# A change to a kernel

A Trainium2 kernel in raw Bass. Each change is traced through the code before it is run; then its result is given, and at the end why.

## The inputs

From the reference program:

~~~python
D_MODEL = 1024
BATCH = 1
SEQ = 1024
DEPTH = 1
DEC_BATCH = 8
DEC_SEQ = 8
PAST_LEN = 8192
PAGE_SIZE = 128
D_MIX = D_MODEL
RG_WIDTH = D_MIX // 2
RG_HEADS = 8
RG_HEAD_DIM = RG_WIDTH // RG_HEADS
CONV_WIDTH = 4
RG_C = 8.0
GLA_WIDTH = D_MIX - RG_WIDTH
GLA_HEADS = 4
GLA_DV = GLA_WIDTH // GLA_HEADS
GLA_DK = GLA_DV // 2
GLA_KEY_WIDTH = GLA_HEADS * GLA_DK
GLA_GATE_RANK = 16
GLA_GATE_NORMALIZER = 16.0
GLA_CHUNK = 32
D_FF = 2816
N_MEM = 256
XA_HEADS = 4
XA_HEAD_DIM = D_MODEL // XA_HEADS
EPS = 1e-6
OFF_RG_X = 0
OFF_RG_Y = OFF_RG_X + RG_WIDTH
OFF_Q = OFF_RG_Y + RG_WIDTH
OFF_K = OFF_Q + GLA_KEY_WIDTH
OFF_V = OFF_K + GLA_KEY_WIDTH
OFF_G = OFF_V + GLA_WIDTH
OFF_A = OFF_G + GLA_WIDTH
D_IN = OFF_A + GLA_GATE_RANK
kernel_name = "hymba_rglru_gla_macaron_memxattn_step"
~~~

The reference program's inputs, by name, type and shape:

~~~text
x_prompt: float32 [1, 1024, 1024]
x_sample: float32 [8, 8, 1024]
cache_mem_k: float32 [8, 256, 4, 256]
cache_mem_v: float32 [8, 256, 4, 256]
state_conv: float32 [8, 3, 512]
state_rglru: float32 [8, 512]
state_gla: float32 [8, 4, 64, 128]
mem_prompt: float32 [1, 256, 1024]
ffn1_norm: float32 [1024]
ffn1_w_gate: float32 [1024, 2816]
ffn1_w_up: float32 [1024, 2816]
ffn1_w_down: float32 [2816, 1024]
mix_norm: float32 [1024]
w_in: float32 [1024, 2576]
conv_w: float32 [4, 512]
conv_b: float32 [512]
rg_w_a: float32 [8, 64, 64]
rg_b_a: float32 [8, 64]
rg_w_x: float32 [8, 64, 64]
rg_b_x: float32 [8, 64]
rg_lambda: float32 [512]
rg_out_norm: float32 [512]
gla_w_a2: float32 [16, 256]
gla_b_a2: float32 [256]
gla_out_norm: float32 [128]
w_out: float32 [1024, 1024]
xattn_norm: float32 [1024]
mem_norm: float32 [1024]
w_cq: float32 [1024, 1024]
w_ck: float32 [1024, 1024]
w_cv: float32 [1024, 1024]
w_co: float32 [1024, 1024]
ffn2_norm: float32 [1024]
ffn2_w_gate: float32 [1024, 2816]
ffn2_w_up: float32 [1024, 2816]
ffn2_w_down: float32 [2816, 1024]
final_norm: float32 [1024]
~~~

## The kernel

This version passes the check below. Parts that the changes do not touch are left out, as marked.

~~~python
from contextlib import ExitStack
import concourse.bass as bass
from concourse import mybir
P = 128
D = 1024
KT = D // P
FF = 2816
FT = FF // P
SEQ, NSEQ, TS = 1024, 8, 8
SAMPLE = NSEQ * TS
TOK = SEQ + SAMPLE
MEM = 256
HEADS = 4
RANK = 16
# ... lines 15 to 17 left out
NS = [384, 384, 320]
NMAX = 384
# ... lines 20 to 35 left out
ITS = FT // 2
FFN_TILES = 6 * ITS
STAGE_TILES = {"rg": (0, 8), "gla": (8, 12), "out": (20, 8), "memk": (28, 8), "memv": (36, 8), "cq": (44, 8), "co": (52, 8)}
STAGES = [("rg", 0), ("gla", 0), ("rg", 1), ("out", 0), ("gla", 1), ("rg", 2), ("out", 1), ("gla", 2),
          ("memk", 0), ("memv", 0), ("out", 2), ("cq", 0), ("co", 0), ("cq", 1), ("co", 1), ("cq", 2), ("co", 2)]
FIRST = {}
_t = 0
for _s in STAGES:
    FIRST[_s] = _t
# ... lines 45 to 50 stand in the diff
    def __init__(self, kind, n, groups, rows, N, outs):
        self.kind, self.n, self.groups, self.rows, self.N, self.outs = kind, n, groups, rows, N, outs
        self.T = (N + P - 1) // P
NORMS = {}
AFTER_XA = [("xan", 1), ("xan", 2), ("ffn2", 0)]
def _norm(kind, n):
# ... lines 57 to 67 left out
    before = list(NORMS.values())
# ... lines 69 to 77 left out
TURN = {}
# ... lines 79 to 162 left out
def program(nc, a, out):
# ... lines 164 to 166 left out
    with ctx:
        def at(name, shape, offset, dtype=F32):
            offset = (offset + 31) // 32 * 32
            size = 4
            for s in shape[1:]:
                size *= s
            assert offset + size <= end, (name, offset + size - end)
            return nc.alloc_sbuf_tensor_at(name, shape, dtype, offset=offset), offset + size
        x, o = at("x", [P, KT, TOK], base)
        sq, o = at("sq", [P, 4, NMAX], o)
        cst, o = at("cst", [P, NC_A], o)
        vec, o = at("vec", [P, NV], o)
# ... lines 179 to 189 stand in the diff
            a_hi[n], o = at(f"a_hi{n}", [P, KT, NS[n]], o, F32R)
            a_lo[n], o = at(f"a_lo{n}", [P, KT, NS[n]], o, F32R)
        h_hi, h_lo = [None] * 2, [None] * 2
        frow, _ = at("frow", [P, 4, TOK], o)
# ... lines 194 to 197 left out
        sq_b, _ = at("sq_b", [P, 4, NMAX], o - 4 * 2 * NMAX)
# ... lines 199 to 203 left out
        S, _ = at("S", [P, 8, 2, P], hole_hi)
        qm, q = at("qm", [P, 2, KT, SAMPLE], hole_hi)
        pt0, _ = at("pt0", [P, 2 * HEADS, P], q)
        cmix, q = at("cmix", [P, NCONST - NC_A], hole_lo)
        pt1, _ = at("pt1", [P, 2 * HEADS, P], q)
# ... lines 209 to 213 left out
        pr, _ = at("pr", [P, 2, HEADS, MEM], hole_raw)
        assert q <= operands
        o = operands
        xn_hi, o = at("xn_hi", [P, KT, NMAX], o, F32R)
        xn_lo, o2 = at("xn_lo", [P, KT, NMAX], o, F32R)
# ... lines 219 to 221 left out
        s0_b, _ = at("s0_b", [P, 2, 2, P], q)
        I, _ = at("I", [P, 4, NMAX], o + 4 * 4 * NMAX)
        o = o2
        mo_lo, o2 = at("mo_lo", [P, KT, NMAX], o, F32R)
        s0_a, _ = at("s0_a", [P, NSEQ - 2, 2, P], o)
        Z, q = at("Z", [P, 2, NMAX], o)
        E_, _ = at("E_", [P, 2, NMAX], q)
        T_, _ = at("T_", [P, 4, NMAX], o + 4 * 4 * NMAX)
        osb, _ = at("osb", [P, 4, NMAX], o + 4 * 4 * NMAX)
        qa, _ = at("qa", [P, KT, NMAX], o)
# ... lines 232 to 237 left out
        memx, _ = at("memx", [P, KT, MEM], o2)
# ... lines 239 to 243 left out
        w_al_hi, o = at("w_al_hi", [P, KT, RANK], o, F32R)
# ... lines 245 to 254 left out
        R, o = at("R", [P, 4, NMAX], o)
# ... lines 256 to 266 left out
        def sem(name):
            return ctx.enter_context(nc.semaphore(name))
        raw_in = [sem(f"raw_in{k}") for k in range(6)]
        x_in = [sem(f"x_in{n}") for n in range(3)]
        const_in, mix_in, mem_in, state_in, s0_in = [sem(k) for k in ("const_in", "mix_in", "mem_in", "state_in", "s0_in")]
# ... lines 272 to 277 stand in the diff
        squared, summed, sq_used = sem("squared"), sem("summed"), sem("sq_used")
        scaled, normed = sem("scaled"), sem("normed")
        bank_full = [sem(f"bank_full{b}") for b in range(8)]
        bank_free = [sem(f"bank_free{b}") for b in range(8)]
        dve_chain, act_chain = sem("dve_chain"), sem("act_chain")
        lam_done, wal_done = sem("lam_done"), sem("wal_done")
        taps_in, taps_out = sem("taps_in"), sem("taps_out")
        conv_done, mult_ready, rg_out = sem("conv_done"), sem("mult_ready"), sem("rg_out")
        decay_done, root_mult, y_done = sem("decay_done"), sem("root_mult"), sem("y_done")
        soft_done, eneg_done, edb_done, silug_done = [sem(k) for k in ("soft_done", "eneg_done", "edb_done", "silug_done")]
        b_out, db_out, qk_out = sem("b_out"), sem("db_out"), sem("qk_out")
        max_done, pr_done, ohi_done = sem("max_done"), sem("pr_done"), sem("ohi_done")
        qm_done, ss_done, sv_done = sem("qm_done"), sem("ss_done"), sem("sv_done")
# ... lines 291 to 293 left out
        def fill_wait(eng, *key):
            b, used, _ = TURN[key]
            if used:
                eng.wait_ge(bank_free[b], used)
        def full_wait(eng, *key):
            b, _, filled = TURN[key]
# ... lines 300 to 304 left out
        def read_wait(eng, *key):
            b, used, _ = TURN[key]
# ... lines 307 to 318 left out
        GATE_UP_STEPS = 6 * ITS
        DOWNS = 3 * KT * ITS
        def wait_source(eng, kind, n):
            if kind == "ffn1":
                eng.wait_ge(x_in[n], 16)
            elif kind == "mix":
                eng.wait_ge(x_added, DOWNS - 3 * KT + KT * (n + 1))
# ... lines 326 to 335 left out
            elif kind == "ffn2":
                eng.wait_ge(evicted, FIRST["co", n] + 8)
            elif kind == "fin":
                eng.wait_ge(x_added, 2 * DOWNS - 3 * KT + KT * (n + 1))
        def squares(kind, q):
            return sq_b if kind == "fin" and q else sq
        def rows_apart(kind, n):
            return kind in ("ffn1", "fin") or kind == "ffn2" and n > 0
        @block.sync
        def _(sp):
            def load_x(n):
                sp.dma_start(x[:, :, tokens(n)], a["x"].rearrange("(k p) t -> p k t", p=P)[:, :, tokens(n)]).then_inc(x_in[n], 16)
# ... lines 348 to 368 stand in the diff
                        sp.wait_ge(ss_done, i - 2)
                    elif i - 3 == NSEQ - 1:
                        full_wait(sp, "sc", 2, 2, 1)
                    else:
# ... lines 373 to 381 stand in the diff
                    sp.dma_start(cmix[:, :], a["consts"][:, NC_A:NCONST]).then_inc(mix_in, 16)
                    sp.dma_start(bd[:, :, :], a["gates"]).then_inc(mix_in, 16)
                    sp.dma_start(w_a2[:, :], a["w_a2"]).then_inc(mix_in, 16)
                    sp.dma_start(h0[:, :, :], a["h0"]).then_inc(mix_in, 16)
                    sp.dma_start(R[:, 0, 0:KT * RANK], a["w_alow"]).then_inc(mix_in, 16)
                    sp.dma_start(taps_s[:, :, :, :], a["conv0"]).then_inc(state_in, 16)
                if t == FIRST["co", 2] + 6:
# ... lines 389 to 396 stand in the diff
                    read_wait(sp, "kv", 2, 1, 3)
                    sp.dma_start(out["s_s"][:, 0:NSEQ - 2], s0_a[:, :, :, :]).then_inc(states_stored, 16)
                    sp.dma_start(out["s_s"][:, NSEQ - 2:NSEQ], s0_b[:, :, :, :]).then_inc(states_stored, 16)
                    sp.dma_start(out["s_p"], S[:, (SEQ // CH) % 8, :, :]).then_inc(states_stored, 16)
                if t == FIRST["out", 2] + 3:
                    sp.wait_ge(evicted, FIRST["memv", 0] + 8)
                    sp.dma_start(out["mem_k"], kmem[:, :, :]).then_inc(stored, 16)
                    sp.dma_start(out["mem_v"], vmem[:, :, :]).then_inc(stored, 16)
# ... lines 405 to 413 stand in the diff
                    if h == 0:
                        sp.wait_ge(normed, p.out0 + 1)
                    else:
                        read_wait(sp, "rb", "fin", n, 0)
                    sp.dma_start(out["y"].rearrange("(k p) t -> p k t", p=P)[:, 4 * h:4 * h + 4, tokens(n)], yb[:, 4 * h:4 * h + 4, tokens(n)])\
                      .then_inc(y_stored, 16)
            sp.wait_ge(y_stored, 16 * 6)
        @block.gpsimd
        def _(pool):
            def low(slot_, count):
# ... lines 424 to 434 stand in the diff
            pool.wait_ge(evicted, FIRST["rg", 2] + 4)
# ... lines 436 to 444 stand in the diff
            def link(ins):
                chain[0] += 1
                ins.then_inc(act_chain, 1)
                act.wait_ge(act_chain, chain[0])
            def prep(slot_, uses):
                act.wait_ge(raw_in[slot_], 16 * uses)
                nc.scalar.activation(w_hi_sb[:, slot_, :], raw[:, slot_, :], ACT.Copy).then_inc(w_hi, 1)
            mix_uses = MIX_TILES // RING
# ... lines 453 to 463 stand in the diff
                    if q == 0:
                        wait_source(act, kind, n)
                        before = [k for k, v in NORMS.items() if v.index == p.index - 1]
                        if before and not rows_apart(*before[0]):
                            act.wait_ge(normed, p.out0)
                    if kind == "fin":
                        act.wait_ge(sq_used, p.sq0 + q - 1)
                        act.wait_ge(hid_done, 2 * GATE_UP_STEPS)
                    elif p.sq0 + q:
                        act.wait_ge(sq_used, p.sq0 + q)
                    nc.scalar.activation(squares(kind, q)[:, :, 0:p.N], norm_source(kind, n, q), ACT.Square).then_inc(squared, 1)
            def norm_root(kind, n):
                p = NORMS[kind, n]
                act.wait_ge(sq_used, p.sq0 + p.quads)
                m = p.groups * p.T
                if p.index >= 2:
                    act.wait_ge(scaled, p.index - 1)
                ins = nc.scalar.activation(st[:, p.index % 2, 0, 0:m], bank("st", kind, n)[:, 0:m], ACT.Sqrt, bias=vec[:, V_EPS:V_EPS + 1],
                                           scale=1.0 / (P * p.rows))
                release(ins, "st", kind, n)
            def norm(kind, n):
                norm_squares(kind, n)
                norm_root(kind, n)
            def ffn(f):
                kinds = (("ffn1", "mix"), ("ffn2", "fin"))[f]
                def step(q0, s, first):
                    _, n = ffn_step(first, s)
                    act.wait_ge(gu_done, f * GATE_UP_STEPS + q0 + s + 1)
                    if f or not first or s >= 2:
                        act.wait_ge(h_done, f * GATE_UP_STEPS + q0 + s - 1)
                    N = NS[n]
                    nc.scalar.activation(sil[:, s % 2, 0:N], ps[:, 4 + 2 * (s % 2), 0:N], ACT.Silu).then_inc(silu_done, 1)
                def body(it, first, last):
                    q0 = 6 * it
                    if first:
                        if f == 0:
# ... lines 500 to 507 stand in the diff
                        norm_root(kinds[0], 1)
                    step(q0, 0, first)
# ... lines 510 to 541 stand in the diff
                    body(it, False, False)
                body(ITS - 1, False, True)
            act.wait_ge(const_in, 32)
            ffn(0)
# ... lines 546 to 557 stand in the diff
                N = NS[n]
                if j in (4, 5):
                    if j == 4:
                        act.wait_ge(wal_done, 2)
# ... lines 562 to 596 left out
            def gla_gate(n):
                N = NS[n]
                act.wait_ge(evicted, FIRST["gla", n] + 12)
# ... lines 600 to 617 left out
            def states():
                act.wait_ge(rg_out, 3)
                act.wait_ge(taps_out, 2)
                act.dma_start(memx[:, :, :], a["mem"].rearrange("(k p) t -> p k t", p=P)).then_inc(mem_in, 16)
# ... lines 622 to 624 left out
                act.dma_start(out["conv_p"], taps_p[:, :, :]).then_inc(stored, 16)
                act.dma_start(out["conv_s"], taps_s[:, :, :, :]).then_inc(stored, 16)
# ... lines 627 to 633 stand in the diff
                        rg_act(n, j)
                    if j == 4:
# ... lines 636 to 639 left out
                    if j == 8 and n < 2:
                        norm_squares("mix", n + 1, (1,))
                if n < 2:
                    norm_root("mix", n + 1)
                gla_keys(n, 0)
                if n == 2:
                    states()
# ... lines 647 to 699 stand in the diff
                act.wait_ge(max_done, i + 1)
                if i >= 2:
                    full_wait(act, "pt", (i - 2) // TT, (i - 2) % TT, 1)
                for h in range(HEADS):
                    ins = nc.scalar.activation(pr[0:w, i % 2, h, :], bank("sc", n, t, h // 2)[0:w, (h % 2) * MEM:(h % 2 + 1) * MEM], ACT.Exp,
# ... lines 705 to 714 left out
            def out_hi(n, t):
                w = P if NPROMPT[n] > t * P else SAMPLE
                if w == P:
                    for q in range(2):
                        full_wait(act, "pv", n, t, q)
                        nc.scalar.activation(mo_hi[:, 4 * q:4 * q + 4, t * P:t * P + P],
                                             bank("pv", n, t, q)[:, :].rearrange("p (a i) -> p a i", a=4), ACT.Copy).then_inc(ohi_done, 1)
                    return
                for q in range(2):
                    full_wait(act, "pv", n, t, q)
                    ins = nc.scalar.activation(pr[0:SAMPLE, (TT * n + t) % 2, 2 * q:2 * q + 2, :],
                                               bank("pv", n, t, q)[0:SAMPLE, :].rearrange("p (a i) -> p a i", a=2), ACT.Copy)
                    release(ins, "pv", n, t, q)
                full_wait(act, "ot", 2)
                nc.scalar.activation(mo_hi[:, :, t * P:t * P + w], bank("ot", 2)[:, 0:8 * w].rearrange("p (a i) -> p a i", a=8), ACT.Copy)\
# ... lines 730 to 742 stand in the diff
                softmax(n, 2)
                probs_copy(n, 1)
                out_hi(n, 0)
# ... lines 746 to 755 stand in the diff
        @block.vector
        def _(dve):
# ... lines 758 to 782 left out
            def norm_rows(kind, n, between=None):
# ... lines 784 to 787 left out
                for half in range(p.groups * p.rows // 4):
                    for r in range(4):
                        row = 4 * half + r
# ... lines 791 to 809 left out
                    src = rowbuf
# ... lines 811 to 814 left out
                    if kind == "rgo":
                        hi, lo = mo_hi[:, 0:4, 0:N], mo_lo[:, 0:4, 0:N]
                    elif kind == "glo":
                        hi, lo = mo_hi[:, 4:8, 0:N], mo_lo[:, 4:8, 0:N]
                    elif kind in ("ffn1", "ffn2"):
                        hi, lo = a_hi[n][:, rows, :], a_lo[n][:, rows, :]
                    else:
                        hi, lo = xn_hi[:, rows, 0:N], xn_lo[:, rows, 0:N]
                    link(nc.vector.tensor_copy(hi, src))
                    nc.vector.tensor_tensor(lo, src, hi.bitcast(F32), ALU.subtract).then_inc(normed, 1)
                    dve.wait_ge(normed, p.out0 + half + 1)
                    if between and half == 0:
                        between()
            def norm_wait_free(kind, n):
                if kind == "mix" and n == 0:
                    dve.wait_ge(gu_done, GATE_UP_STEPS)
                if kind == "mix" and n:
                    dve.wait_ge(tile_done, FIRST["gla", n - 1] + 12)
                if kind == "mem":
                    dve.wait_ge(tile_done, FIRST["gla", 2] + 12)
                if kind == "rgo" and n == 2:
                    dve.wait_ge(states_stored, 16 * 3)
                if kind == "xan":
                    if n == 0:
                        dve.wait_ge(tile_done, FIRST["memv", 0] + 8)
                    else:
                        dve.wait_ge(tile_done, FIRST["cq", n - 1] + 8)
                if kind == "ffn2" and n == 0:
                    dve.wait_ge(tile_done, FIRST["cq", 2] + 8)
            def norm(kind, n):
                norm_head(kind, n)
                norm_wait_free(kind, n)
                norm_rows(kind, n)
            def ffn(f):
                G, X, Q = f * GATE_UP_STEPS, f * DOWNS, 3 * KT
                kinds = (("ffn1", "mix"), ("ffn2", "fin"))[f]
                def body(it, first, last=False):
                    q0 = 6 * it
                    for s in range(6):
# ... lines 854 to 867 left out
                        dve.wait_ge(silu_done, G + q0 + s + 1)
                        if f or not first or s >= 2:
                            dve.wait_ge(hid_done, G + q0 + s - 1)
                        nc.vector.tensor_tensor(hf[:, s % 2, 0:N], sil[:, s % 2, 0:N], ps[:, b + 1, 0:N], ALU.mult).then_inc(h_done, 1)
                        if f or not first:
                            dve.wait_ge(down_done, X + Q * it - Q + KT * (n + 1))
                        dve.wait_ge(h_done, G + q0 + s + 1)
                        nc.vector.tensor_copy(h_hi[ft][:, tokens(n)], hf[:, s % 2, 0:N]).then_inc(hhi_done, 1)
                        dve.wait_ge(hhi_done, G + q0 + s + 1)
                        nc.vector.tensor_tensor(h_lo[ft][:, tokens(n)], hf[:, s % 2, 0:N], h_hi[ft][:, tokens(n)].bitcast(F32), ALU.subtract)\
                          .then_inc(hid_done, 1)
                    for n in range(3):
                        def add(m):
                            d = X + Q * it + KT * n + m
                            dve.wait_ge(down_done, d + 1)
# ... lines 883 to 897 left out
                body(0, True)
                with dve.Fori(1, ITS - 1) as it:
# ... lines 900 to 918 stand in the diff
                    if j < 4:
                        np_ = NPROMPT[n]
                        if n == 2:
                            nc.vector.tensor_copy(xs[:, j, :, 3:3 + TS], ps[:, t % RING, np_:N].rearrange("p (b t) -> p b t", t=TS))
                        ins = nc.vector.tensor_copy(xbuf[:, j, 3:3 + np_], ps[:, t % RING, 0:np_])
# ... lines 924 to 935 left out
            def evict_values(n):
                t = FIRST["gla", n]
                dve.wait_ge(tile_done, t + 4)
# ... lines 939 to 944 left out
            def rg_conv(n):
                np_, N = NPROMPT[n], NS[n]
                dve.wait_ge(evicted, FIRST["rg", n] + 4)
# ... lines 948 to 998 left out
                ins = nc.vector.tensor_copy(al[:, 0:N], bank("low", n)[0:RANK, 0:N])
# ... lines 1000 to 1022 left out
            def gla_scaled(n):
# ... lines 1024 to 1026 left out
                dve.wait_ge(evicted, FIRST["gla", n] + 8)
# ... lines 1028 to 1073 left out
            dve.wait_ge(down_done, DOWNS)
# ... lines 1075 to 1080 left out
            dve.wait_ge(wal_done, 1)
            nc.vector.tensor_tensor(w_al_lo[:, :, :], R[:, 0, 0:KT * RANK].rearrange("p (k r) -> p k r", k=KT),
                                    w_al_hi[:, :, :].bitcast(F32), ALU.subtract).then_inc(wal_done, 1)
# ... lines 1084 to 1092 left out
            link(nc.vector.tensor_scalar(rgc[:, 4, :], vec[:, V_LAM:V_LAM + 4], -1.0, 0.0, ALU.mult, ALU.max))
            link(nc.vector.tensor_tensor(rgc[:, 3, :], rgc[:, 3, :], rgc[:, 4, :], ALU.add))
            link(nc.vector.tensor_scalar(rgc[:, 5, :], rgc[:, 3, :], 8.0, None, ALU.mult))
# ... lines 1096 to 1103 stand in the diff
                    evict("gla", n, j)
                    if n < 2 and j in (5, 10):
                        norm_sum("mix", n + 1, j // 10)
# ... lines 1107 to 1113 left out
                if n < 2:
                    norm_wait_free("mix", n + 1)
# ... lines 1116 to 1118 left out
                    norm_rows("mix", n + 1, first_half_of_tile_1)
# ... lines 1120 to 1135 left out
                else:
# ... lines 1137 to 1140 left out
                    norm_wait_free("mem", 0)
# ... lines 1142 to 1154 left out
                    for j in range(5, 8):
                        evict("memk", 0, j)
                    norm_head("glo", n)
# ... lines 1158 to 1165 stand in the diff
                        ins.then_inc(evicted, 4)
                    norm_sum("xan", 0, 0)
                for j in range(8 if n < 2 else 4):
# ... lines 1169 to 1207 left out
            def sample_queries(lo, hi):
                if lo == 0:
                    dve.wait_ge(evicted, FIRST["cq", 2] + 8)
# ... lines 1211 to 1218 left out
            norm_wait_free("xan", 0)
# ... lines 1220 to 1222 left out
            for n in range(3):
                beside = AFTER_XA[n]
# ... lines 1225 to 1242 left out
                norm_wait_free(*beside)
# ... lines 1244 to 1248 left out
            dve.wait_ge(evicted, MIX_TILES)
# ... lines 1250 to 1255 left out
        def _(pe):
# ... lines 1257 to 1276 left out
            def norm_spread(kind, n):
                p = NORMS[kind, n]
                if kind == "mix" and n:
                    pe.wait_ge(evicted, FIRST["gla", n - 1] + 12)
# ... lines 1281 to 1289 left out
            def norm(kind, n):
                norm_stats(kind, n)
# ... lines 1292 to 1298 stand in the diff
                        ft, n = ffn_step(first, s)
                        if first and s == 0 and f == 0:
                            norm("ffn1", 0)
                        if first and s in (0, 2):
                            norm_stats(kinds[0], n + 1, (0,))
                        if first and ft == 0:
                            pe.wait_ge(normed, NORMS[kinds[0], n].out0 + 1)
                        if n == 0:
                            pe.wait_ge(w_lo, T0 + 6 * it + 2 * ft + 2)
                        if f or not first or s >= 2:
                            pe.wait_ge(h_done, G + 6 * it + s - 1)
                        for u in range(2):
                            w = 2 * ft + u
                            for k in range(KT):
                                if first and ft == 0 and u == 0 and k == 4:
                                    pe.wait_ge(normed, NORMS[kinds[0], n].out0 + 2)
                                c = slice(k * P, k * P + P)
                                ins = split_mm(ps[:, 4 + 2 * (s % 2) + u, 0:NS[n]], w_hi_sb[:, w, c], w_lo_sb[:, w, c],
                                               a_hi[n][:, k, :], a_lo[n][:, k, :], k == 0, k == KT - 1)
                            if u:
                                ins.then_inc(gu_done, 1)
                            if first and s in (0, 2) and u == 0:
                                norm_stats(kinds[0], n + 1, (1,))
                            if first and s in (0, 2) and u:
                                norm_spread(kinds[0], n + 1)
                    pe.wait_ge(w_lo, T0 + 6 * it + 6)
                    for n in range(3):
                        pe.wait_ge(hid_done, G + 6 * it + (2 * n + 2 if first else 3 + n + 1))
                        for m in range(KT):
                            if last and n == 1 and m == 4:
                                pe.wait_ge(h_done, G + GATE_UP_STEPS)
                                norm_stats(kinds[1], 0, (0,))
                            if last and n == 2 and m == 4:
                                norm_spread(kinds[1], 0)
                            if f or not first or KT * n + m >= 4:
                                pe.wait_ge(x_added, X + Q * it + KT * n + m - 3)
                            c = slice(m * P, m * P + P)
                            for ft in range(2):
                                ins = split_mm(ps[:, m % 4, 0:NS[n]], w_hi_sb[:, 4 + ft, c], w_lo_sb[:, 4 + ft, c],
                                               h_hi[ft][:, tokens(n)], h_lo[ft][:, tokens(n)], ft == 0, ft == 1)
                            ins.then_inc(down_done, 1)
                        if last and n == 1:
                            norm_stats(kinds[1], 0, (1,))
                body(0, True)
# ... lines 1343 to 1350 stand in the diff
                    if norm_of and k in (0, 4):
                        pe.wait_ge(normed, NORMS[norm_of].out0 + k // 4 + 1)
                    c = slice(k * P, k * P + P)
                    ins = split_mm(ps[:, k4, 0:N], w_hi_sb[:, k4, c], w_lo_sb[:, k4, c], hi[:, k, 0:N], lo[:, k, 0:N],
                                   k == 0, k == KT - 1)
                ins.then_inc(tile_done, 1)
# ... lines 1357 to 1371 stand in the diff
                        for i in range((N + P - 1) // P):
                            r = slice(i * P, min(N, i * P + P))
                            w = r.stop - r.start
                            nc.tensor.matmul(ps[0:w, i, :], hi[:, k, r], w_hi_sb[:, k4, c], start=(k == 0), stop=False)
                            nc.tensor.matmul(ps[0:w, i, :], lo[:, k, r], w_hi_sb[:, k4, c], start=False, stop=False)
                            ins = nc.tensor.matmul(ps[0:w, i, :], hi[:, k, r], w_lo_sb[:, k4, c], start=False, stop=(k == KT - 1))
                    ins.then_inc(tile_done, 1)
# ... lines 1379 to 1384 left out
            def low_rank(n):
                N = NS[n]
                if n == 0:
                    pe.wait_ge(wal_done, 2)
                fill_wait(pe, "low", n)
# ... lines 1390 to 1393 left out
            def decay_logits(n):
                N = NS[n]
                read_wait(pe, "low", n)
# ... lines 1397 to 1414 left out
                        ins = nc.tensor.matmul(bank("at", n, t, e)[0:w, p * w:p * w + w], qk[rows, 2 + p, cols], qk[rows, p, cols],
                                               start=True, stop=True)
# ... lines 1417 to 1431 left out
            def gla_b(n, t):
# ... lines 1433 to 1448 left out
                for p in range(2):
                    for at_, width, state in parts:
                        last = p == 1 and at_ + width == w
# ... lines 1452 to 1471 left out
            pe.wait_ge(x_added, DOWNS)
            tiles(FIRST["rg", 0], 2, xn_hi, xn_lo, NS[0], ("mix", 0))
            for n in range(3):
                low_rank(n)
                token_tiles(FIRST["gla", n], xn_hi, xn_lo, NS[n])
                decay_logits(n)
                gates(n)
                tiles(FIRST["gla", n] + 4, 1, xn_hi, xn_lo, NS[n])
                if n < 2:
                    norm_stats("mix", n + 1, (0,))
                tiles(FIRST["gla", n] + 8, 1, xn_hi, xn_lo, NS[n])
                if n < 2:
                    norm_stats("mix", n + 1, (1,))
                    norm_spread("mix", n + 1)
                gla_a(n, 0)
                gla_a(n, 1)
                if n == 2:
                    pe.wait_ge(evicted, FIRST["gla", 2] + 12)
                    norm_stats("mem", 0, (0,))
# ... lines 1491 to 1497 stand in the diff
                    norm_stats("rgo", n)
                    gla_b(n, 1)
# ... lines 1500 to 1509 left out
                else:
                    norm_stats("mem", 0, (1,))
                    gla_a(n, 2)
# ... lines 1513 to 1519 stand in the diff
                    gla_sample_kv(0, 4)
                    memk_tile(2)
# ... lines 1522 to 1542 left out
            def scores(n, t):
                i = TT * n + t
                if t == 0:
                    pe.wait_ge(evicted, FIRST["cq", n] + 8)
# ... lines 1547 to 1623 left out
            for n in range(3):
                beside = AFTER_XA[n]
                tiles(FIRST["cq", n], 1, xn_hi, xn_lo, NS[n], ("xan", n))
                norm_stats(*beside, (0,))
                tiles(FIRST["cq", n] + 4, 1, xn_hi, xn_lo, NS[n])
# ... lines 1629 to 1650 left out
                    tiles(FIRST["co", n], 2, mo_hi, mo_lo, NS[n])
                else:
                    tiles(FIRST["co", n], 2, mo_hi, mo_lo, NS[n])
# ... lines 1654 to 1659 left out
def kernel(**inputs):
# ... lines 1661 to 1673 left out
    rg, q, k, v, g, low = np.split(w_in, [1024, 1280, 1536, 2048, 2560], axis=1)
    mix_tiles = np.concatenate([tiles(rg), wide(v), tiles(q), tiles(k), tiles(g), tiles(i["w_out"]), tiles(i["w_ck"]), wide(i["w_cv"]),
# ... lines 1676 to 1733 left out
~~~

## The check

Each version is built for the chip and then run in the instruction-level simulator with its race detector on. The run must end, and the outputs must be finite and agree with the reference within bounds. A version can fail by a data race, a semaphore race, a deadlock, NaN or inf, wrong values, a read of memory that it has not written, or a refusal by the build. The simulator fills memory that was never written with NaN and refuses most reads of bytes that still belong to an earlier tile. The race detector takes semaphore waits and drains, with what follows from them, as order. Queue order serves between TensorE's matmuls and transposes, except in the row-tile case below; on another engine it does not order a compute instruction's write after an earlier compute instruction's read, whatever the distance. It also counts as data races, when nothing orders them, two engines on one PSUM bank and 32-partition quadrant, reads included; two matmuls from different row tiles of one tiling mode into one bank and quadrant; and two Pool instructions in which different Q7 cores both read or both write the same 16 partitions, the cores being counted from each operand's start partition. A wait on an engine's compute instruction covers its earlier compute instructions. Most reads of SBUF or PSUM bytes last written under another tensor's name are refused, padding included.

## Change 1, to the kernel above

~~~diff
--- before.py
+++ after.py
@@ -45,6 +45,9 @@
     _t += STAGE_TILES[_s[0]][1]
 MIX_TILES = _t
 RING = 4
+ROWS = sum(v[1] for v in STAGE_TILES.values())
+STAGED = ROWS // (ITS - 1)
+assert STAGED * (ITS - 1) == ROWS and STAGED == 6
 def ffn_step(first, s):
     return (s % 2, s // 2) if first else (s // 3, s % 3)
 class Norm:
@@ -179,11 +182,14 @@
         rgc, o = at("rgc", [P, 8, 4], o)
         st, o = at("st", [P, 2, 2, 12], o)
         o = (o + 63) // 64 * 64
-        w_hi_sb, o = at("w_hi_sb", [P, 6, 1024], o, F32R)
-        ffn_lo = o
-        w_lo_sb, o = at("w_lo_sb", [P, 6, 1024], o, F32R)
-        raw, o = at("raw", [P, 6, 1024], o)
-        operands = o
+        w_sb, ffn_end = at("w_sb", [P, 2, 6, 1024], o, F32R)
+        w_raw, _ = at("w_raw", [P, 2, 6, 1024], o)
+        w_hi_sb, w_lo_sb, raw = w_sb[:, 0], w_sb[:, 1], w_raw[:, 1]
+        ffn_lo = o + 6 * 4096
+        st_w, _ = at("st_w", [P, 3, 2, 1024], ffn_end, F32R)
+        st_raw, operands = at("st_raw", [P, 3, 2, 1024], ffn_end)
+        o = operands
+        split = nc.dram_tensor("split", [ROWS, P, 2, 1024], F32, kind="Internal").ap()
         yb, _ = at("yb", [P, KT, TOK], operands)
         a_hi, a_lo = [None] * 3, [None] * 3
         for n in range(3):
@@ -272,6 +278,8 @@
         kc_in = [sem(f"kc_in{k}") for k in range(3)]
         stored, states_stored, y_stored = sem("stored"), sem("states_stored"), sem("y_stored")
         w_hi, w_lo = sem("w_hi"), sem("w_lo")
+        stage_in, stage_out = [sem(f"stage_in{k}") for k in range(3)], [sem(f"stage_out{k}") for k in range(3)]
+        stage_hi, stage_lo = sem("stage_hi"), sem("stage_lo")
         gu_done, silu_done, h_done, hhi_done, hid_done = [sem(k) for k in ("gu_done", "silu_done", "h_done", "hhi_done", "hid_done")]
         down_done, x_added = sem("down_done"), sem("x_added")
         tile_done, evicted = sem("tile_done"), sem("evicted")
@@ -348,21 +356,54 @@
             load_x(0)
             sp.dma_start(cst[:, :], a["consts"][:, 0:NC_A]).then_inc(const_in, 16)
             sp.dma_start(vec[:, 0:NV], a["vectors"]).then_inc(const_in, 16)
-            def ffn_loads(f, it, first):
+            def ffn_load(f, it, k):
                 src = [a[f"ffn{f + 1}_{w}"] for w in ("gate", "up", "gate", "up", "down", "down")]
+                half = (0, 0, 1, 1, 0, 1)[k]
+                sp.dma_start(raw[:, k, :], src[k][bass.ds(2 * it + half, 1), :, :].rearrange("a p n -> p (a n)")).then_inc(raw_in[k], 16)
+            def stage_load(it, j):
+                if not (isinstance(it, int) and it == 0 and j < 3):
+                    sp.wait_ge(stage_out[j % 3], 16 * (2 * it + j // 3))
+                sp.dma_start(st_raw[:, j % 3, 1, :], a["mix_tiles"][bass.ds(STAGED * it + j, 1), :, :].rearrange("a p n -> p (a n)"))\
+                  .then_inc(stage_in[j % 3], 16)
+            def stage_store(it, j):
+                sp.wait_ge(stage_lo, STAGED * it + j + 1)
+                sp.dma_start(split[bass.ds(STAGED * it + j, 1), :, :, :].rearrange("a p h n -> p (a h) n"), st_w[:, j % 3, :, :].bitcast(F32))\
+                  .then_inc(stage_out[j % 3], 16)
+            def ffn_loads(f):
+                G, X = f * GATE_UP_STEPS, f * DOWNS
                 for k in range(6):
-                    if not first:
-                        sp.wait_ge(w_lo, f * (FFN_TILES + MIX_TILES) + 6 * it + k - 5)
-                    elif f and k < RING:
-                        sp.wait_ge(w_lo, FFN_TILES + MIX_TILES - RING + k + 1)
+                    if f and k < RING:
+                        sp.wait_ge(tile_done, MIX_TILES - RING + k + 1)
                     elif f and k == RING:
                         sp.wait_ge(evicted, MIX_TILES)
                         sp.wait_ge(stored, 16 * 5)
                     elif k in (2, 4):
                         load_x(k // 2)
-                    half = (0, 0, 1, 1, 0, 1)[k]
-                    sp.dma_start(raw[:, k, :], src[k][bass.ds(2 * it + half, 1), :, :].rearrange("a p n -> p (a n)"))\
-                      .then_inc(raw_in[k], 16)
+                    ffn_load(f, 0, k)
+                def body(it, first):
+                    if f == 0:
+                        for j in range(3):
+                            stage_load(it, j)
+                    sp.wait_ge(gu_done, G + 6 * it + (5 if first else 3))
+                    ffn_load(f, it + 1, 0)
+                    ffn_load(f, it + 1, 1)
+                    if f == 0:
+                        for j in range(3):
+                            stage_store(it, j)
+                        for j in range(3, 6):
+                            stage_load(it, j)
+                    sp.wait_ge(gu_done, G + 6 * it + 6)
+                    ffn_load(f, it + 1, 2)
+                    ffn_load(f, it + 1, 3)
+                    if f == 0:
+                        for j in range(3, 6):
+                            stage_store(it, j)
+                    sp.wait_ge(down_done, X + 3 * KT * (it + 1))
+                    ffn_load(f, it + 1, 4)
+                    ffn_load(f, it + 1, 5)
+                body(0, True)
+                with sp.Fori(1, ITS - 1) as it:
+                    body(it, False)
             def cache_loads():
                 for i in range(3, 2 * NSEQ):
                     if i - 3 < NSEQ - 1:
@@ -373,9 +414,9 @@
                         sp.wait_ge(sv_done, i - 2 - NSEQ)
                     src = a["cache_k"][i, :, :] if i < NSEQ else a["cache_v"][i - NSEQ, :, :]
                     sp.dma_start(kc[:, i % 3, :], src).then_inc(kc_in[i % 3], 16)
-            ffn_loads(0, 0, True)
-            with sp.Fori(1, ITS) as it:
-                ffn_loads(0, it, False)
+            ffn_loads(0)
+            for k in range(3):
+                sp.wait_ge(stage_out[k], 16 * 2 * (ITS - 1))
             for t in range(MIX_TILES):
                 if t == 4:
                     sp.wait_ge(down_done, DOWNS)
@@ -389,8 +430,11 @@
                     cache_loads()
                 stage = max((s for s in STAGES if FIRST[s] <= t), key=lambda s: FIRST[s])
                 row = STAGE_TILES[stage[0]][0] + t - FIRST[stage]
-                sp.wait_ge(w_lo, FFN_TILES + t - RING + 1 if t >= RING else FFN_TILES - 6 + t + 1)
-                sp.dma_start(raw[:, t % RING, :], a["mix_tiles"][row, :, :]).then_inc(raw_in[t % RING], 16)
+                if t < RING:
+                    sp.wait_ge(gu_done, GATE_UP_STEPS)
+                else:
+                    sp.wait_ge(tile_done, t - RING + 1)
+                sp.dma_start(w_sb[:, :, t % RING, :].bitcast(F32), split[row, :, :, :]).then_inc(raw_in[t % RING], 16)
                 if t == FIRST["memk", 0] + 7:
                     for b in range(NSEQ):
                         read_wait(sp, "kvs", b)
@@ -405,9 +449,7 @@
                 if t == FIRST["cq", 2]:
                     for i in range(3):
                         sp.dma_start(kc[:, i, :], a["cache_k"][i, :, :]).then_inc(kc_in[i], 16)
-            ffn_loads(1, 0, True)
-            with sp.Fori(1, ITS) as it:
-                ffn_loads(1, it, False)
+            ffn_loads(1)
             for n in range(3):
                 p = NORMS["fin", n]
                 for h in range(2):
@@ -424,11 +466,28 @@
                 pool.wait_ge(w_hi, count)
                 nc.gpsimd.tensor_tensor(w_lo_sb[:, slot_, :], raw[:, slot_, :], w_hi_sb[:, slot_, :].bitcast(F32), ALU.subtract)\
                   .then_inc(w_lo, 1)
-            with pool.Fori(0, ITS) as it:
-                for k in range(6):
-                    low(k, 6 * it + k + 1)
-            for k in range(3):
-                low(k, FFN_TILES + k + 1)
+            def stage_low(it, j):
+                pool.wait_ge(stage_hi, STAGED * it + j + 1)
+                nc.gpsimd.tensor_tensor(st_w[:, j % 3, 1, :], st_raw[:, j % 3, 1, :], st_w[:, j % 3, 0, :].bitcast(F32), ALU.subtract)\
+                  .then_inc(stage_lo, 1)
+            def ffn(f):
+                before = f * FFN_TILES
+                for k in range(4):
+                    low(k, before + k + 1)
+                with pool.Fori(0, ITS - 1) as it:
+                    low(4, before + 6 * it + 5)
+                    low(5, before + 6 * it + 6)
+                    if f == 0:
+                        for j in range(3):
+                            stage_low(it, j)
+                    for k in range(4):
+                        low(k, before + 6 * it + 7 + k)
+                    if f == 0:
+                        for j in range(3, 6):
+                            stage_low(it, j)
+                low(4, before + 6 * ITS - 1)
+                low(5, before + 6 * ITS)
+            ffn(0)
             pool.wait_ge(state_in, 16)
             nc.gpsimd.tensor_copy(xs[:, :, :, 0:3], taps_s[:, :, :, :]).then_inc(taps_in, 1)
             pool.wait_ge(taps_in, 1)
@@ -436,9 +495,7 @@
             nc.gpsimd.tensor_copy(taps_s[:, :, :, :], xs[:, :, :, TS:TS + 3]).then_inc(taps_out, 1)
             nc.gpsimd.tensor_copy(taps_p[:, :, :], xbuf[:, :, NPROMPT[2]:NPROMPT[2] + 3]).then_inc(taps_out, 1)
             pool.wait_ge(w_lo, FFN_TILES + MIX_TILES)
-            with pool.Fori(0, ITS) as it:
-                for k in range(6):
-                    low(k, FFN_TILES + MIX_TILES + 6 * it + k + 1)
+            ffn(1)
         @block.scalar
         def _(act):
             chain = [0]
@@ -453,11 +510,9 @@
             def ffn_prep(f, it, k):
                 before = f * (ITS + (mix_uses if k < RING else 0))
                 prep(k, before + it + 1)
-            def mix_prep(t):
-                if t < MIX_TILES:
-                    if t >= RING:
-                        act.wait_ge(tile_done, t - RING + 1)
-                    prep(t % RING, ITS + t // RING + 1)
+            def stage_prep(it, j):
+                act.wait_ge(stage_in[j % 3], 16 * (2 * it + j // 3 + 1))
+                nc.scalar.activation(st_w[:, j % 3, 0, :], st_raw[:, j % 3, 1, :], ACT.Copy).then_inc(stage_hi, 1)
             def norm_squares(kind, n, quads=(0, 1)):
                 p = NORMS[kind, n]
                 for q in quads[:p.quads]:
@@ -500,8 +555,6 @@
                             norm("ffn1", 0)
                             norm_squares("ffn1", 1, (0,))
                         for k in range(4):
-                            if f:
-                                act.wait_ge(tile_done, MIX_TILES - RING + k + 1)
                             ffn_prep(f, 0, k)
                             if k == (3 if f else 1):
                                 norm_squares(kinds[0], 1, (1,))
@@ -510,32 +563,30 @@
                     if first:
                         norm_squares(kinds[0], 2, (0,))
                     for k in (4, 5):
-                        if not first:
-                            act.wait_ge(down_done, f * DOWNS + 3 * KT * it)
                         ffn_prep(f, it, k)
                         if first and k == 5:
                             norm_squares(kinds[0], 2, (1,))
                             norm_root(kinds[0], 2)
                         step(q0, k - 3, first)
+                    if f == 0 and not last:
+                        for j in range(3):
+                            stage_prep(it, j)
                     step(q0, 3, first)
                     if not (first or last):
-                        act.wait_ge(gu_done, f * GATE_UP_STEPS + q0 + 3)
                         ffn_prep(f, it + 1, 0)
                     step(q0, 4, first)
                     if not last:
                         if first:
-                            act.wait_ge(gu_done, f * GATE_UP_STEPS + q0 + 5)
                             ffn_prep(f, it + 1, 0)
                         ffn_prep(f, it + 1, 1)
                     step(q0, 5, first)
                     if not last:
-                        act.wait_ge(gu_done, f * GATE_UP_STEPS + q0 + 6)
                         ffn_prep(f, it + 1, 2)
                         ffn_prep(f, it + 1, 3)
+                        if f == 0:
+                            for j in range(3, 6):
+                                stage_prep(it, j)
                     else:
-                        if f == 0:
-                            for t in range(3):
-                                mix_prep(t)
                         norm(kinds[1], 0)
                 body(0, True, False)
                 with act.Fori(1, ITS - 1) as it:
@@ -546,12 +597,8 @@
             lam = vec[:, V_LAM:V_LAM + 4]
             link(nc.scalar.activation(rgc[:, 0, :], lam, ACT.Abs))
             nc.scalar.activation(rgc[:, 1, :], rgc[:, 0, :], ACT.Exp, scale=-1.0).then_inc(lam_done, 1)
-            for t in range(8):
-                mix_prep(FIRST["rg", 0] + t + 3)
-                if t == 4:
-                    act.wait_ge(mix_in, 16 * 5)
-                    nc.scalar.activation(w_al_hi[:, :, :], R[:, 0, 0:KT * RANK].rearrange("p (k r) -> p k r", k=KT), ACT.Copy)\
-                      .then_inc(wal_done, 1)
+            act.wait_ge(mix_in, 16 * 5)
+            nc.scalar.activation(w_al_hi[:, :, :], R[:, 0, 0:KT * RANK].rearrange("p (k r) -> p k r", k=KT), ACT.Copy).then_inc(wal_done, 1)
             act.wait_ge(lam_done, 2)
             nc.scalar.activation(rgc[:, 3, :], rgc[:, 2, :], ACT.Ln).then_inc(lam_done, 1)
             def rg_act(n, j):
@@ -627,7 +674,6 @@
                 act.dma_start(out["h"], hlast[:, :, :]).then_inc(stored, 16)
             for n in range(3):
                 for j in range(12):
-                    mix_prep(FIRST["gla", n] + j + 3)
                     if j == 3 and n < 2:
                         norm_squares("mix", n + 1, (0,))
                     if j != 5:
@@ -647,53 +693,27 @@
                 gla_keys(n, 1)
                 gla_gate(n)
                 if n < 2:
-                    tile = FIRST["rg", n + 1] + 3
-                    mix_prep(tile)
                     gla_outs(n, 0)
                     norm_squares("rgo", n)
-                    mix_prep(tile + 1)
                     gla_keys(n, 2)
-                    mix_prep(tile + 2)
                     gla_outs(n, 1)
                     norm_root("rgo", n)
-                    mix_prep(tile + 3)
                     gla_outs(n, 2)
-                    mix_prep(tile + 4)
                     norm_squares("glo", n)
-                    mix_prep(tile + 5)
                     norm_root("glo", n)
-                    mix_prep(tile + 6)
-                    mix_prep(tile + 7)
                 else:
-                    tile = FIRST["memk", 0] + 3
-                    mix_prep(tile)
                     norm_squares("mem", 0, (0,))
                     gla_outs(n, 0)
                     norm_squares("mem", 0, (1,))
                     gla_keys(n, 2)
                     norm_root("mem", 0)
                     gla_outs(n, 1)
-                    mix_prep(tile + 1)
                     gla_outs(n, 2)
-                    mix_prep(tile + 2)
-                    mix_prep(tile + 3)
                     norm_squares("rgo", n)
-                    mix_prep(tile + 4)
                     norm_root("rgo", n)
-                    mix_prep(tile + 5)
-                    mix_prep(tile + 6)
                     norm_squares("glo", n)
-                    mix_prep(tile + 7)
                     norm_root("glo", n)
-                    for j in range(8, 16):
-                        mix_prep(tile + j)
-                    norm_squares("xan", 0, (0,))
-                for j in range(8):
-                    mix_prep(FIRST["out", n] + j + 3)
-                    if n == 2 and j == 1:
-                        norm_squares("xan", 0, (1,))
-                    if n == 2 and j == 4:
-                        norm_root("xan", 0)
+                    norm("xan", 0)
             def softmax(n, t):
                 w = P if NPROMPT[n] > t * P else SAMPLE
                 i = TT * n + t
@@ -730,13 +750,7 @@
                   .then_inc(ohi_done, 1)
             for n in range(3):
                 beside = AFTER_XA[n]
-                for j in range(8):
-                    mix_prep(FIRST["cq", n] + j + 3)
-                    if j == 1:
-                        norm_squares(*beside, (0,))
-                    if j == 5:
-                        norm_squares(*beside, (1,))
-                norm_root(*beside)
+                norm(*beside)
                 softmax(n, 0)
                 softmax(n, 1)
                 probs_copy(n, 0)
@@ -746,10 +760,7 @@
                 probs_copy(n, 2)
                 out_hi(n, 1)
                 out_hi(n, 2)
-                for j in range(8):
-                    mix_prep(FIRST["co", n] + j + 3)
-                    if n == 2 and j == 3:
-                        norm_squares("ffn2", 1, (0,))
+            norm_squares("ffn2", 1, (0,))
             ffn(1)
             norm("fin", 1)
             norm("fin", 2)
@@ -900,19 +911,9 @@
                     body(it, False)
                 body(ITS - 1, False, True)
             ffn(0)
-            def mix_low(t):
-                if t >= MIX_TILES:
-                    return
-                k = t % RING
-                dve.wait_ge(w_hi, FFN_TILES + t + 1)
-                if t == 3:
-                    dve.wait_ge(w_lo, FFN_TILES + 3)
-                nc.vector.tensor_tensor(w_lo_sb[:, k, :], raw[:, k, :], w_hi_sb[:, k, :].bitcast(F32), ALU.subtract).then_inc(w_lo, 1)
             def evict(kind, n, j):
                 t = FIRST[kind, n] + j
                 N = NS[n]
-                if not (kind == "gla" and j < 4):
-                    mix_low(t + 3)
                 dve.wait_ge(tile_done, t + 1)
                 src = ps[:, t % RING, 0:N]
                 if kind == "rg":
@@ -1096,8 +1097,6 @@
             nc.vector.tensor_scalar(rgc[:, 6, :], rgc[:, 3, :], -8.0, None, ALU.mult).then_inc(lam_done, 1)
             for n in range(3):
                 low_rank(n)
-                for j in range(3, 7):
-                    mix_low(FIRST["gla", n] + j)
                 evict_values(n)
                 z_vec(n)
                 for j in range(4, 12):
@@ -1158,8 +1157,6 @@
                     norm_rows("glo", n)
                     for half in range(2):
                         t = FIRST["memv", 0] + 4 * half
-                        for j in range(3, 7):
-                            mix_low(t + j)
                         dve.wait_ge(tile_done, t + 4)
                         for i in range(2):
                             ins = nc.vector.tensor_copy(vmem[:, i, 512 * half:512 * half + 512], ps[:, i, :])
@@ -1292,7 +1289,7 @@
                 norm_spread(kind, n)
             def ffn(f):
                 kinds = (("ffn1", "mix"), ("ffn2", "fin"))[f]
-                T0 = f * (FFN_TILES + MIX_TILES)
+                T0 = f * FFN_TILES
                 G, X, Q = f * GATE_UP_STEPS, f * DOWNS, 3 * KT
                 def body(it, first, last=False):
                     for s in range(6):
@@ -1343,8 +1340,10 @@
                 with pe.Fori(1, ITS - 1) as it:
                     body(it, False)
                 body(ITS - 1, False, True)
-            def tile(t, k4, hi, lo, N, norm_of=None):
-                pe.wait_ge(w_lo, t + FFN_TILES + 1)
+            def weights_wait(k4, group):
+                pe.wait_ge(raw_in[k4], 16 * (ITS + group + 1))
+            def tile(t, k4, group, hi, lo, N, norm_of=None):
+                weights_wait(k4, group)
                 if not (isinstance(t, int) and t < 4):
                     pe.wait_ge(evicted, t - 3)
                 for k in range(KT):
@@ -1357,15 +1356,15 @@
             def tiles(first, groups, hi, lo, N, norm_of=None):
                 if first < 4 or groups == 1:
                     for t in range(first, first + RING * groups):
-                        tile(t, t % RING, hi, lo, N, norm_of if t == first else None)
+                        tile(t, t % RING, t // RING, hi, lo, N, norm_of if t == first else None)
                 else:
                     with pe.Fori(0, groups) as g:
                         for k4 in range(RING):
-                            tile(first + RING * g + k4, k4, hi, lo, N)
+                            tile(first + RING * g + k4, k4, first // RING + g, hi, lo, N)
             def token_tiles(first, hi, lo, N):
                 pe.wait_ge(evicted, first)
                 for k4 in range(4):
-                    pe.wait_ge(w_lo, FFN_TILES + first + k4 + 1)
+                    weights_wait(k4, first // RING)
                     for kk in range(2):
                         k = 2 * k4 + kk
                         c = slice(kk * 512, kk * 512 + 512)
@@ -1491,7 +1490,7 @@
                 gla_b(n, 0)
                 if n < 2:
                     def rg_tile(j):
-                        tile(FIRST["rg", n + 1] + j, j % RING, xn_hi, xn_lo, NS[n + 1], None if j else ("mix", n + 1))
+                        tile(FIRST["rg", n + 1] + j, j % RING, (FIRST["rg", n + 1] + j) // RING, xn_hi, xn_lo, NS[n + 1], None if j else ("mix", n + 1))
                     rg_tile(0)
                     gla_a(n, 2)
                     rg_tile(1)
@@ -1513,7 +1512,7 @@
                     norm_spread("mem", 0)
                     gla_b(n, 1)
                     def memk_tile(j):
-                        tile(FIRST["memk", 0] + j, j % RING, xn_hi, xn_lo, MEM, None if j else ("mem", 0))
+                        tile(FIRST["memk", 0] + j, j % RING, (FIRST["memk", 0] + j) // RING, xn_hi, xn_lo, MEM, None if j else ("mem", 0))
                     memk_tile(0)
                     gla_b(n, 2)
                     memk_tile(1)
~~~

### Trace

1. Hunks in diff order.
   - Constants: ROWS, STAGED.
   - Layout: `w_sb`, `w_raw`, `st_w`, `st_raw`, and `split` in DRAM.
   - Semaphores: `stage_in`, `stage_out`, `stage_hi`, `stage_lo`.
   - Sync queue: FFN loads move into loops with `stage_load` and `stage_store`. Mixer tiles load straight from `split` into `w_sb`.
   - Pool: `low` in a rotated loop, plus `stage_low`. The three mixer lows are dropped and `ffn(1)` replaces the second loop.
   - ScalarE: `mix_prep` is removed, `stage_prep` is added, and several `gu_done`, `down_done` and `tile_done` waits are removed.
   - VectorE: `mix_low` is removed everywhere.
   - TensorE: `T0 = f * FFN_TILES`, and mixer waits move from `w_lo` to `raw_in`.

2. Constants. STAGE_TILES widths give 8+12+8+8+8+8+8 = 60 rows. ITS = 22 // 2 = 11, so STAGED = 60 // 10 = 6 and the assert holds. MIX_TILES = 24 (rg) + 36 (gla) + 24 (out) + 16 (memk, memv) + 24 (cq) + 24 (co) = 148. FFN_TILES = 66.

3. Space. The old three buffers took 72 KiB. The new pair takes 48 KiB and staging takes 3·2·4096 = 24 KiB, so `operands` stays at the same distance. Growth is nil.

4. Does the aliasing of `raw` and `w_lo_sb` break a read? `raw = w_raw[:, 1]` lies on `w_sb[:, 1]`. The DMA writes `raw`, ScalarE and Pool read `raw`, and Pool then writes `w_lo_sb` in place, element by element. TensorE reads only `w_sb`. Before the next `raw` read comes another DMA under the name `w_raw`. In the mixer the DMA writes `w_sb` and TensorE reads `w_sb`. For `st_raw`, half 1 is loaded under that name and read under it, and both `st_w` halves are written before the store reads them. Names agree.

5. FFN slot reuse, now that ScalarE's waits are gone. In trip 0 the order is `(s % 2, s // 2)`: slots 0 and 1 (ft 0) are used at s = 0, 2, 4, so `gu_done` 5 is right. In later trips ft 0 is s = 0..2, so 3 is right. Slots 2 and 3 wait for 6; slots 4 and 5 wait for `down_done` 24·(it+1). The removed ScalarE waits are now implied through `raw_in`, because the load itself waits. TensorE had waited on `w_lo` before using a slot, so Pool's read and write precede the reload too. Trip 9 loads it+1 = 10, which makes 11 loads per slot; `prep` for the last trip asks 16·11.

6. Can the staging ring stall or race? At it = 0, j = 0..2 load freely. j = 3 waits `stage_out[0]` ≥ 16, posted by the store of j = 0. At it = 5, j = 0 waits 16·10, after ten stores through that slot; at it = 9, j = 5 waits 16·19. ScalarE waits `stage_in` 16·(2it + j//3 + 1), so its overwrite of the high half follows the finished store. Each in-flight slot has its own semaphore, as the Trainium skill's DMA page requires.

7. Cross-engine order in the loop. Sync issues the next slots 0 and 1 before it waits for `stage_lo`. ScalarE runs `stage_prep` 0..2 after step 2, and Pool runs low 4, low 5, then `stage_low` 0..2. For the second half, the loads of 3..5 and of next slots 2, 3 are issued before stores 3..5. ScalarE preps 2, 3 and then stages; Pool does lows 0..3 and then stages. No cycle appears. Sync ends with `stage_out` ≥ 320 on all three, so `split` has landed before it is read.

8. Mixer weights. Tiles 0..3 wait `gu_done` 66, after the last use of slots 0..3. Tile t ≥ 4 waits `tile_done` t−3. TensorE waits `raw_in` 16·(11 + t//4 + 1); tile 0 asks 192 and tile 147 asks 16·48 = 768, that is 11 + 37 loads. All stage starts are multiples of 4, so `first // RING` is exact. The second FFN's prep of slot 0 asks 16·49, which matches.

9. Counts of `w_hi` and `w_lo` with the mixer increments gone. The removed blocks are ScalarE's `prep` of mixer tiles (`w_hi`), Pool's `low(k, FFN_TILES + k + 1)` for three tiles, and VectorE's `mix_low`, `.then_inc(w_lo, 1)`, for the other 145. Together these gave 148 to `w_lo`. Now Pool's `ffn(0)` posts 4 + 10·6 + 2 = 66, and the next increments are in `ffn(1)`. `before = f * FFN_TILES` and `T0 = f * FFN_TILES` follow the new count.

10. Does every wait on `w_lo` follow it too? Between the taps copies and `ffn(1)` on Pool stands the unchanged context line `pool.wait_ge(w_lo, FFN_TILES + MIX_TILES)`. It asks 66 + 148 = 214. At that point `w_lo` is 66. The only printed instruction left that raises it is `low`, called on Pool itself, behind this wait. `stage_low` raises `stage_lo`, not `w_lo`. The value can never arrive.

11. Consequence. Sync reaches `ffn_loads(1)` and fills slots 0..3. ScalarE's `ffn(1)` preps them and brings `w_hi` to 70. TensorE's second FFN waits `w_lo` ≥ 66 + 2 = 68 at s = 0. Pool never issues `low(0, 67)`, so TensorE stops, `gu_done` stays at 66, and ScalarE and VectorE wait behind it. This holds on every schedule.

12. Remaining places. `norm(*beside)` and `norm("xan", 0)` keep squares, then root, in the former order, with `wait_source` inside. `norm_squares("ffn2", 1, (0,))` still waits on `evicted`. `w_al_hi` still waits on `mix_in` 80, loaded by sync without any dependence on ScalarE's later work. The regions behind `hole_lo` and `hole_raw` are defined in lines left out.

13. Weighing. The first FFN, the staging and the mixer weights trace cleanly. The stale Pool threshold of 214 against a reachable 66 is certain and stops the second FFN, so the forecast is a hang after the mixer and attention, before any `y` is stored.

Verdict before the run: it deadlocks (chance of passing: 3 in 100).

### Result

The version deadlocked.

~~~text
DeadlockException: Deadlock detected!
simulate(): machine quiescent with 46 timeline(s) still parked — deadlock:
  core 0 I-10027: parked on SemWait { wait: SyncWait { sync_type: semaphore, id: 114, ant_name: Some("kc_in0"), wait_mode: sem_ge_imm, wait_value: Some(32), wait_reg: None }, receive_overhead_ns: 29 }
  core 0 I-1463: parked on SemWait { wait: SyncWait { sync_type: semaphore, id: 179, ant_name: Some("max_done"), wait_mode: sem_ge_imm, wait_value: Some(9), wait_reg: None }, receive_overhead_ns: 4 }
  core 0 I-3426: parked on SemWait { wait: SyncWait { sync_type: semaphore, id: 183, ant_name: Some("ss_done"), wait_mode: sem_ge_imm, wait_value: Some(4), wait_reg: None }, receive_overhead_ns: 7 }
[cut]
~~~

## Trying a fix

The message, which is cut, shows `kc_in0` parked at 32 and `max_done` parked at 9, likely the last sample softmax. The first three `kc` loads give each `kc_in` 16; 32 on slot 0 needs i = 3 of `cache_loads`. Sync calls it before tile `FIRST["co", 2] + 6`. The change's `sp.wait_ge(tile_done, t - RING + 1)` makes tile `FIRST["co", 2] + 4` wait for the first `co` tile of n = 2, whose operands need that sample attention. The old `w_lo` wait was met by preparation ahead of use. Only four `co` tiles can now precede the attention, so `cache_loads` must run before the fifth; weakening the slot wait would race. Separately, the trace's step 10 holds: Pool's 214 exceeds the reachable 66. That stale wait must go too, since `w_hi` already orders each low.

~~~diff
--- before.py
+++ after.py
@@ -427,5 +427,5 @@
                     sp.dma_start(R[:, 0, 0:KT * RANK], a["w_alow"]).then_inc(mix_in, 16)
                     sp.dma_start(taps_s[:, :, :, :], a["conv0"]).then_inc(state_in, 16)
-                if t == FIRST["co", 2] + 6:
+                if t == FIRST["co", 2] + RING:
                     cache_loads()
                 stage = max((s for s in STAGES if FIRST[s] <= t), key=lambda s: FIRST[s])
@@ -495,5 +495,4 @@
             nc.gpsimd.tensor_copy(taps_s[:, :, :, :], xs[:, :, :, TS:TS + 3]).then_inc(taps_out, 1)
             nc.gpsimd.tensor_copy(taps_p[:, :, :], xbuf[:, :, NPROMPT[2]:NPROMPT[2] + 3]).then_inc(taps_out, 1)
-            pool.wait_ge(w_lo, FFN_TILES + MIX_TILES)
             ffn(1)
         @block.scalar
~~~

Tiles 0 to 3 of the last `co` stage need only the finished `cq` tiles, so sync reaches `cache_loads` and the attention can drain before tile 4 is asked for. Pool then follows `w_hi` 67 onward, and TensorE's threshold of 68 becomes reachable. Counts and space stay as traced. The risk is an order that the dropped VectorE increments supplied to left-out lines, or a race in the second FFN, which this run never reached. Chance of passing: 77 in 100.

The patched version passed the check.

The run confirms that both edits together end the deadlock with accepted values; the patched version was not run on a chip. The patch cures the fault: it moves `cache_loads()` two tiles earlier and drops a stale Pool wait, and staging through `split` stays whole. Tiles 144 and 145 now load behind the cache loads, but it gives up nothing by that: their waits already ask for `co` tiles that need the attention fed by those loads. The Pool hunk was not run alone, so its need rests on the count. "Likely the last sample softmax" leans on left-out lines.

## Why change 1 failed

The rule comes from the code: a wait must not stand ahead of what satisfies it on the same queue. Here tile 144's wait stood ahead of `cache_loads()` at tile 146. Before the change, `mix_prep` and `mix_low` split tiles three ahead of their use, so sync got past tile 144 without TensorE's first "co" tile of n = 2. For the second fault, a threshold must follow the increments that are left. A chip would hang too; the Trainium skill's debugging page lists unsatisfiable waits as a cause.

The trace in hindsight. The forecast of a deadlock was right, but by another cause than the waits printed. Step 10 found a real second deadlock, whose wait the patched version removes; no run shows it alone. Step 8 had the deciding fact, "Tile t ≥ 4 waits `tile_done` t−3", yet t = 144 (141) was never set against `cache_loads()` at 146.

Step 11 is false: "Sync reaches `ffn_loads(1)`" and "brings `w_hi` to 70". Sync stops before tile 144 and ScalarE never leaves the attention, so `w_hi` stays at 66. The printed part of the message does not show sync's own wait; its place follows from the code and from `kc_in0` parked at 32. Step 13 is false: "mixer weights trace cleanly" and "a hang after the mixer and attention"; it hangs inside the attention, with sync at tile 144's load. Step 12 rested in part on left-out lines.

To carry over. When a load's wait changes from an operand-prepared count that runs ahead to a consumer-finished count, check every other DMA later on that same queue: whether the consumer now waited for needs it. When a producer's increments are removed, search unchanged lines for thresholds on that semaphore.
